# A change to a kernel

A Trainium2 kernel in raw Bass for eight cores. Each change is traced through the code before it is run; then its result is given, and at the end why.

## The inputs

From the reference program:

~~~python
D_MODEL = 1024
BATCH = 1
SEQ = 2048
DEPTH = 1
D_MIX = D_MODEL
D_CONV = D_MIX // 2
CONV_KERNEL = 31
D_GLA_V = D_MIX - D_CONV
D_GLA_K = D_GLA_V // 2
GLA_HEADS = 4
HEAD_K = D_GLA_K // GLA_HEADS
HEAD_V = D_GLA_V // GLA_HEADS
GATE_RANK = 16
GATE_TAU = 16.0
CHUNK = 64
D_FF = ((8 * D_MODEL + 3 * 256 - 1) // (3 * 256)) * 256
D_IN = 2 * D_CONV + 2 * D_GLA_K + 2 * D_GLA_V + GATE_RANK
EPS = 1e-6
kernel_name = "hybrid_conv_gla_adaln_block"
_drawn_inputs = setup_inputs
def setup_inputs(seed: int = 0) -> dict:
    key = jax.random.key(seed)
    ks = jax.random.split(key, 20)
    f32 = jnp.float32
    def nrm(k, shape, scale):
        return jax.random.normal(k, shape, f32) * scale
    return {
        "x": nrm(ks[0], (BATCH, SEQ, D_MODEL), 1.0),
        "c": nrm(ks[1], (BATCH, D_MODEL), 1.0),
        "w_ada": nrm(ks[2], (DEPTH, D_MODEL, 6 * D_MODEL), D_MODEL ** -0.5),
        "b_ada": nrm(ks[3], (DEPTH, 6 * D_MODEL), 0.02),
        "g_mix": 1.0 + nrm(ks[4], (DEPTH, D_MODEL), 0.02),
        "w_in": nrm(ks[5], (DEPTH, D_MODEL, D_IN), D_MODEL ** -0.5),
        "conv_w": nrm(ks[6], (DEPTH, CONV_KERNEL, D_CONV), CONV_KERNEL ** -0.5),
        "conv_b": nrm(ks[7], (DEPTH, D_CONV), 0.02),
        "ln_g": 1.0 + nrm(ks[8], (DEPTH, D_CONV), 0.02),
        "ln_b": nrm(ks[9], (DEPTH, D_CONV), 0.02),
        "w_a2": nrm(ks[10], (DEPTH, GATE_RANK, D_GLA_K), GATE_RANK ** -0.5),
        "b_a2": nrm(ks[11], (DEPTH, D_GLA_K), 0.02),
        "gla_norm_g": 1.0 + nrm(ks[12], (DEPTH, HEAD_V), 0.02),
        "w_out": nrm(ks[13], (DEPTH, D_MIX, D_MODEL), D_MIX ** -0.5),
        "g_ffn": 1.0 + nrm(ks[14], (DEPTH, D_MODEL), 0.02),
        "w_ffn_in": nrm(ks[15], (DEPTH, D_MODEL, 2 * D_FF), D_MODEL ** -0.5),
        "w_ffn_out": nrm(ks[16], (DEPTH, D_FF, D_MODEL), D_FF ** -0.5),
        "w_ada_final": nrm(ks[17], (D_MODEL, 2 * D_MODEL), D_MODEL ** -0.5),
        "b_ada_final": nrm(ks[18], (2 * D_MODEL,), 0.02),
        "g_final": 1.0 + nrm(ks[19], (D_MODEL,), 0.02),
    }
def setup_inputs(seed=0):
    import zlib
    import numpy as np
    out = dict(_drawn_inputs(seed))
    spreads = {}
    factors = {'g_mix': 4.868,
     'conv_b': 48.919,
     'ln_g': 64.0,
     'ln_b': 64.0,
     'b_a2': 8.0,
     'gla_norm_g': 8.0,
     'g_ffn': 15.584,
     'g_final': 9.499,
     'b_ada_final': 3.147}
    for name, (base, spread) in spreads.items():
        noise = np.random.default_rng([zlib.crc32(name.encode()), seed]).standard_normal(out[name].shape)
        drawn = base * np.exp(spread * noise) if base else spread * noise
        out[name] = __import__('jax').numpy.asarray(drawn.astype(out[name].dtype))
    for name, factor in factors.items():
        out[name] = (out[name] * factor).astype(out[name].dtype)
    return out
~~~

## The kernel

This version passes the check below. Parts that the changes do not touch are left out, as marked.

~~~python
from contextlib import ExitStack
import numpy as np
import concourse.bass as bass
from concourse import mybir
ALU = mybir.AluOpType
ACT = mybir.ActivationFunctionType
F32 = mybir.dt.float32
F32R = mybir.dt.float32r
U8 = mybir.dt.uint8
CORES = 8
P = 128
EPS = 1e-6
GATE_TAU = 16.0
C = 128
LEVELS = [64, 32, 16, 8, 4, 2, 1]
T, D = 2048, 1024
OWN = T // CORES
NCH = OWN // C
TAPS, DC = 31, 512
HALO = TAPS - 1
TH = HALO + OWN
KD = D // P
CT = DC // P
RANK, DK = 16, 256
KT = DK // P
HV, DV = 512, 128
# ... lines 27 to 30 left out
PT = (T - OWN) // P
KA = RANK + DK
A = KT * NCH
W = 1024
RAW = 5
SPLIT = 6
# ... lines 37 to 39 left out
L = range(len(LEVELS))
# ... lines 41 to 44 left out
FIRST = (["a", "k0", "k1", "q0", "q1"] + [f"{s}{j}" for j in range(CT) for s in ("cg", "cv")]
         + [f"v{i}" for i in range(4)])
EARLIER = [n for i in range(PT + 1) for n in [f"xt{i}"] * (i < PT) + [f"xn{i - 1}"] * (i > 0)]
GATES = [f"og{j}" for j in range(CT)]
WOUT = [f"wo{k}" for k in range(KD)]
FFN = [f"{s}{f}" for f in range(FT) for s in ("ga", "up", "dn")]
STREAM = FIRST + EARLIER + GATES + WOUT + FFN
LAG = 2
# ... lines 53 to 57 left out
    USED += ([f"ga{_f}", f"up{_f}"] if _f < FT else []) + ([f"dn{_f - 1}"] if _f else [])
# ... lines 59 to 68 stand in the diff
         + [(PLACE[f"xn{i}"] + RAW, s) for i in sorted(BESIDE_TILE) for s in BESIDE_TILE[i]]
         + [(PLACE["ga0"], s) for s in BESIDE_OUT]
         + [(PLACE[f"dn{f}"] + 3 + RAW, s) for f in sorted(BESIDE_FFN) for s in BESIDE_FFN[f]])
SUMS = [s for _, s in FREED]
# ... lines 73 to 84 stand in the diff
COL, NCOL = {}, 0
# ... lines 86 to 88 left out
class Line:
    def __init__(self, sem, names):
        self.sem, self.names, self.next = sem, list(names), 0
        self.at = {n: i + 1 for i, n in enumerate(self.names)}
    def done(self, instruction, name):
        assert self.names[self.next] == name, (self.names[self.next], name)
        self.next = (self.next + 1) % len(self.names)
        instruction.then_inc(self.sem, 1)
    def wait(self, engine, name, unit=0):
        value = unit * len(self.names) + self.at[name]
        if value > 0:
            engine.wait_ge(self.sem, value)
def build_program():
# ... lines 102 to 122 left out
    d_cw = dram("cw", [CT, P, W])
    d_u = dram("u_rows", [CT, P, TH + 1], kind="Internal")
# ... lines 125 to 132 left out
    with ExitStack() as ctx:
        def sem(name):
            return ctx.enter_context(nc.semaphore(name))
# ... lines 136 to 144 left out
            def restart(self, at=0):
                self.next = self.base + at
                return self
            def put(self, name, shape, dtype=F32):
                size = int(np.prod(shape)) * (1 if dtype == U8 else 4)
                t = nc.alloc_sbuf_tensor_at(name, [P, *shape], dtype, offset=base + self.next)
                self.next += (size + 31) // 32 * 32
                assert self.next <= self.limit, (name, self.next, self.limit)
                return t
# ... lines 154 to 156 left out
        ones = r.put("ones", [P])
# ... lines 158 to 160 left out
        valid = r.put("valid_sb", [PT])
        eps = r.put("eps", [1])
        cact = r.put("cact", [KD])
        mods = {name: r.put(name, [KD]) for name in ("m_sh1", "m_sc1", "m_sh2", "m_sc2", "gain1", "gain2")}
        e_ssq = r.put("e_ssq", [PT])
        e_rstd = r.put("e_rstd", [PT])
# ... lines 167 to 169 left out
        raw = Region(RAW * W * 4).put("raw", [RAW, W])
        hi = Region(SPLIT * W * 4).put("hi", [SPLIT, W], F32R)
        lo = Region(SPLIT * W * 4).put("lo", [SPLIT, W], F32R)
# ... lines 173 to 187 left out
        cb = r_xo.put("cb", [KA])
        e_at = r_xo.put("e_at", [C])
        e_la = r_xo.put("e_la", [2, DK])
        e_tmp = r_xo.put("e_tmp", [DK])
        e_ksum = r_xo.put("e_ksum", [DK])
# ... lines 193 to 197 left out
        u4 = [r_wka.put("u4a", [PARTS, TH - 2])]
        cw = [r_wka.put("cwa", [PARTS * GROUPS, STEP])]
        e_ka = r_wka.restart().put("e_ka", [2, KA])
        e_dec = r_wka.put("e_dec", [2, DK])
        e_hi = r_wka.put("e_hi", [2, DK], F32R)
        e_lo = r_wka.put("e_lo", [2, DK], F32R)
        sq = r_wka.restart().put("sq", [D])
# ... lines 205 to 213 left out
        r_lq = Region(28 * 1024)
        lev = r_lq.put("lev", [len(LEVELS), A * C])
        ql = r_lq.put("ql", [len(LEVELS), A, 2, C // 2])
# ... lines 217 to 229 stand in the diff
        r_g = Region(6 * A * C * 4)
        g_la = r_g.put("g_la", [A * C])
# ... lines 232 to 235 left out
        g_ecum = r_g.put("g_ecum", [A * C])
# ... lines 237 to 252 left out
        r_u = Region(CT * (TH + 1 + OWN) * 4)
# ... lines 254 to 259 stand in the diff
        la_lo = r_m.restart().put("la_lo", [2, DK], F32R)
        sog = r_m.restart().put("sog", [CT, OWN])
        r_s = Region(2 * OWN * 4)
        xrs = r_s.put("xrs", [TH])
        la_hi = r_s.restart().put("la_hi", [2, DK], F32R)
# ... lines 265 to 267 left out
        bank = [ctx.enter_context(nc.psum_tensor(f"bank{b}", [P, NM], F32)) for b in range(8)]
# ... lines 269 to 283 left out
        loaded = [sem(f"loaded{s}") for s in range(RAW)]
        ada0_in = [sem(f"ada0_in{s}") for s in range(SLOTS0)]
# ... lines 286 to 293 stand in the diff
        set_a = Line(sem("set_a"), ["cact", "later", "upto", "ones"])
        zero_p = Line(sem("zero_p"), ["u", "qd", "st", "ql"])
# ... lines 296 to 298 left out
        gain_v = Line(sem("gain_v"), ["sc1", "gain1"] + [f"sh1-{b}" for b in range(KD // 2)] + ["sh_bc", "cb", "sh2", "sc2", "gain2"])
# ... lines 300 to 305 left out
        wk_v = Line(sem("wk_v"), [f"lo{k}" for k in range(KD)])
        cb_p = Line(sem("cb_p"), ["cb"])
# ... lines 308 to 310 left out
        proj_v = Line(sem("proj_v"), [s + str(j) for j in range(CT) for s in ("uh", "cv")])
        og_a = Line(sem("og_a"), GATES)
        conv_p = Line(sem("conv_p"), [f"c{j}" for j in range(CT)])
        conv_a = Line(sem("conv_a"), [f"c{j}" for j in range(CT)])
        gl_p = Line(sem("gl_p"), ["z", "kn"] + [f"lev{l}" for l in L] + ["diag0", "diag1"])
        gl_a = Line(sem("gl_a"), ["abs", "exp", "ln", "qb0", "qb1", "ecum"] + [f"kdec{a}" for a in range(A)]
                    + ["lexp0", "lexp1", "kn"])
        gl_v = Line(sem("gl_v"), ["min", "la"] + [f"cum{a}" for a in range(A)]
# ... lines 319 to 325 stand in the diff
        e_e, e_aT, e_h, e_gh = sem("e_exp"), sem("e_aT"), sem("e_kdhi"), sem("e_gatehi")
        ev_g = Line(sem("ev_g"), ["min", "la"])
# ... lines 328 to 334 stand in the diff
                     + [n for m in LATE[3:] for n in [f"{m}-lo"] + [f"{m}-{h}" for h in range(2)]] + ["gf"])
        row_a = Line(sem("row_a"), LATE[3:])
        ln_p = Line(sem("ln_p"), ["mean", "v"])
        ln_v = Line(sem("ln_v"), ["c01", "c23", "sum"] + [f"d{j}" for j in range(CT)] + ["q01", "q23", "squares"]
# ... lines 339 to 342 left out
        s_a = Line(sem("s_a"), [f"t{k}" for k in range(KD)]
                   + ["s", "sq0", "sq1", "ln0", "rstd0", "ln1", "rstd1", "hi0", "hi1"])
        s_v = Line(sem("s_v"), [f"mt{k}" for k in range(KD)] + ["s1"]
                   + [f"{s}{n}" for n in range(NCH) for s in ("g", "sog", "y", "lo")])
        QUARTER = [(n, h) for n in range(NCH) for h in range(2)]
# ... lines 348 to 368 left out
        def through(engine, name):
            engine.wait_ge(used, RELEASED[name])
# ... lines 371 to 379 left out
        def _(sp):
            def stream(name):
# ... lines 382 to 384 left out
                sp.dma_start(raw[:, n % RAW], source(name)).then_inc(loaded[n % RAW], 16)
            def matrices(s):
                m, k = SUMS[s]
                if s >= 2:
# ... lines 389 to 412 stand in the diff
# ... lines 413 to 428 left out
            sp.dma_start(wka[:], d_wka).then_inc(wka_in, 16)
            for s in range(2):
                matrices(s)
# ... lines 432 to 445 stand in the diff
# ... lines 446 to 454 left out
        def _(pool):
            zero_p.done(pool.memset(u[:, :, TH:TH + 1], 0.0), "u")
            zero_p.done(pool.memset(qd[:], 0.0), "qd")
            xn_p.wait(pool, "ss3")
# ... lines 459 to 479 stand in the diff
                    if j:
                        pool.wait_ge(es_p, j)
                    pool.tensor_tensor(e_ksum[:], e_ksum[:], e_dec[:, j % 2], ALU.add).then_inc(es_p, 1)
# ... lines 483 to 490 left out
        def _(act):
            def first_part(name):
# ... lines 493 to 496 left out
                act.activation(hi[:, n % SPLIT], raw[:, n % RAW], ACT.Copy).then_inc(split_hi, 1)
            def earlier_rstd(i, part):
# ... lines 499 to 510 stand in the diff
                    e_sq.wait(act, "ln", i)
                    e_sq.done(act.activation(e_rstd[:, i:i + 1], e_rstd[:, i:i + 1], ACT.Exp, scale=-0.5), "rstd")
# ... lines 513 to 566 left out
            def own_levels(part):
                ls = slice(0, 4) if part == 0 else slice(4, len(LEVELS))
                gl_v.wait(act, f"subk{3 if part == 0 else L[-1]}")
                gl_a.done(act.activation(lev[:, ls], lev[:, ls], ACT.Exp), f"lexp{part}")
# ... lines 571 to 613 left out
            def earlier_gate(i):
                act.wait_ge(ep_z, i + 1)
                if i:
                    ev_g.wait(act, "la", i - 1)
                e_g.done(act.activation(e_tmp[:], bank[i % 2][:, 0:DK], ACT.Abs), "abs")
                e_g.wait(act, "abs", i)
                e_g.done(act.activation(e_tmp[:], e_tmp[:], ACT.Exp, scale=-1.0), "exp")
                e_g.wait(act, "exp", i)
                e_g.done(act.activation(e_tmp[:], e_tmp[:], ACT.Ln, bias=ones[:, 0:1]), "ln")
# ... lines 623 to 641 left out
            for part in range(2):
                earlier_rstd(0, part)
            for i in range(PT + LAG):
# ... lines 645 to 652 stand in the diff
# ... lines 653 to 656 left out
                if 1 <= i <= PT:
                    ev_g.wait(act, "la", j)
                    if j >= 2:
                        act.wait_ge(ep_r, j)
# ... lines 661 to 667 stand in the diff
                    act.wait_ge(ep_t, i + 1)
                    set_v.wait(act, "eaT")
# ... lines 670 to 675 stand in the diff
                        act.wait_ge(ev_lo, j - 1)
                        act.wait_ge(es_p, j - 1)
                    act.activation(e_dec[:, j % 2], bank[2][:, 0:DK], ACT.Exp).then_inc(e_e, 1)
# ... lines 679 to 699 left out
            def own_gate_out(j):
                through(act, f"og{j}")
                og_a.done(act.activation(sog[:, j], bank[j % 2][:, 0:OWN], ACT.Silu), f"og{j}")
# ... lines 703 to 706 left out
            s_p.wait(act, "ksum")
            through(act, f"xt{PT - 1}")
# ... lines 709 to 716 stand in the diff
            first_part("wo3")
            ln_v.wait(act, f"lo{CT - 1}")
# ... lines 719 to 725 stand in the diff
                first_part(f"wo{n + 4}")
# ... lines 727 to 774 left out
        def _(dve):
            def second_part(name):
                n = PLACE[name]
                dve.wait_ge(split_hi, n + 1)
                dve.tensor_tensor(lo[:, n % SPLIT], raw[:, n % RAW], hi[:, n % SPLIT].bitcast(F32),
                                  ALU.subtract).then_inc(split_lo, 1)
# ... lines 781 to 815 left out
                gain_v.done(dve.tensor_tensor(mods["m_sh1"][:, 2 * b:2 * b + 2], bank[1 + b][:, 0:2],
                                              vecs[:, COL["sh1"] + 2 * b:COL["sh1"] + 2 * b + 2], ALU.add), f"sh1-{b}")
# ... lines 818 to 820 left out
            for k in range(KD):
                h_a.wait(dve, f"hi{k}")
                gain_v.wait(dve, f"sh1-{k // 2}")
                h_v.done(dve.scalar_tensor_tensor(h_lo[:, k], xo[:, k], mods["m_sh1"][:, k:k + 1], h_hi[:, k].bitcast(F32),
                                                  ALU.add, ALU.subtract), f"lo{k}")
                if k % 2 and k // 2 + 2 < KD // 2:
                    own_shift(k // 2 + 2)
                if k == 1:
# ... lines 829 to 837 stand in the diff
            def fold(k0, k1):
                for k in range(k0, k1):
                    wk_a.wait(dve, f"hi{k}")
# ... lines 841 to 845 left out
                gain_v.done(dve.tensor_copy(cb[:], bank[7][:, 0:KA]), "cb")
# ... lines 847 to 884 left out
            def own_picks(l0, l1):
                if l0 == 0:
                    zero_p.wait(dve, "st")
                for l in range(l0, l1):
                    s = LEVELS[l]
                    gl_p.wait(dve, f"lev{l}")
                    if l:
                        gl_v.wait(dve, f"pick{l - 1}")
                    gl_v.done(dve.copy_predicated(pairs(st_all, s)[:, :, s:2 * s],
                                                  masks[:, l * NM:(l + 1) * NM].rearrange("p (r w) -> p r w", w=s),
                                                  bank[4 + (l + 2) % 4][:].rearrange("p (r w) -> p r w", w=s)), f"pick{l}")
            def own_diagonal():
                gl_v.wait(dve, f"pick{L[-1]}")
                for n in range(NCH):
                    gl_p.wait(dve, f"diag{n}")
                    gl_v.done(dve.copy_predicated(st[:, n].rearrange("p h t -> p (h t)"), masks[:, len(LEVELS) * NM:
                                                  (len(LEVELS) + 1) * NM], bank[5 + n][:]), f"pickd{n}")
# ... lines 902 to 926 left out
            def mask(l):
# ... lines 928 to 931 left out
                set_v.done(dve.tensor_copy(to, of.rearrange("p (a w) -> p a w", a=1).to_broadcast([P, NM // w, w])), f"mask{l}")
# ... lines 933 to 939 stand in the diff
# ... lines 940 to 943 left out
                if n in beside:
# ... lines 945 to 952 stand in the diff
# ... lines 953 to 977 left out
            def row_sum(to, name, h, b):
                dve.wait_ge(row_in[{"gt1": 0, "gt2": 1, "scf": 2, "shf": 3}[name]], 16)
                sum_p.wait(dve, f"{name}-{h}")
                row_v.done(dve.tensor_tensor(to[:, half(h)], b[:], to[:, half(h)], ALU.add), f"{name}-{h}")
            def second_gain():
                sum_p.wait(dve, "sc2")
                gain_v.done(dve.tensor_tensor(mods["m_sc2"][:], bank[3][:, 0:KD], vecs[:, COL["sc2"]:COL["sc2"] + KD], ALU.add), "sc2")
                gain_v.wait(dve, "sc2")
                gain_v.done(dve.scalar_tensor_tensor(mods["gain2"][:], mods["m_sc2"][:], 1.0,
# ... lines 987 to 1019 stand in the diff
                    second_part(f"og{i - PT + 1}")
# ... lines 1021 to 1066 stand in the diff
                s_v.wait(dve, f"g{n}")
# ... lines 1068 to 1070 left out
                s_v.done(dve.tensor_tensor(oy[:, n], bank[0 if n == 0 else 3][:], rs[:, n], ALU.mult), f"y{n}")
# ... lines 1072 to 1079 stand in the diff
                if step == 0:
# ... lines 1081 to 1129 left out
                ff_v.done(dve.tensor_tensor(act_lo[:, f % 2], af[:, f % 2], act_hi[:, f % 2].bitcast(F32), ALU.subtract), "lo")
# ... lines 1131 to 1163 left out
        def _(pe):
# ... lines 1165 to 1167 left out
            def free(ins, name):
                free.count += 1
                assert RELEASED[name] == free.count, name
                ins.then_inc(used, 1)
# ... lines 1172 to 1250 left out
            def own_diagonal():
                gl_a.wait(pe, "qb1")
                for n in range(NCH):
                    gl_v.wait(pe, f"pick{3 + n}")
                    for f in range(KT):
                        ins = pe.matmul(bank[5 + n][:, f * 2 * C:(f + 1) * 2 * C], fn(g_k[:], f, n),
                                        qd[:, f * NCH + n].rearrange("p e t -> p (e t)"), start=True, stop=True)
                    gl_p.done(ins, f"diag{n}")
            def second_shift():
                ada_v.wait(pe, f"sh2{KD - 1}")
# ... lines 1261 to 1268 stand in the diff
                    proj_a.wait(pe, f"cg{CT - 1}")
                else:
                    conv_a.wait(pe, f"c{j - 1}")
                for g in range(GROUPS):
                    for q in range(PARTS):
                        ins = pe.matmul(b[q * STEP:(q + 1) * STEP, j % 2 * OWN:(j % 2 + 1) * OWN], cw[buf][:, q * GROUPS + g],
# ... lines 1275 to 1281 stand in the diff
                    for m in range(NCH):
# ... lines 1283 to 1296 left out
            def earlier_project(i):
# ... lines 1298 to 1303 left out
                else:
                    for name in PROJ[-4:]:
                        if PROJ.index(name) % 4 == i % 4:
                            (proj_v if name in BY_V else proj_a).wait(pe, name)
                c = [slice(k * P, (k + 1) * P) for k in range(KD)]
# ... lines 1309 to 1315 stand in the diff
                    set_a.wait(pe, "upto")
# ... lines 1317 to 1324 left out
            def earlier_turn(i):
                pe.wait_ge(ev_ka, i + 1)
                pe.transpose(bank[i % 2][:, KA:KA + P], e_ka[:, i % 2, 0:P], eye[:]).then_inc(ep_t, 1)
            def earlier_gate(i):
                pe.wait_ge(e_aT, i + 1)
                if i == 0:
                    set_v.wait(pe, "eaT")
                pe.matmul(bank[i % 2][:, 0:DK], e_at[0:RANK + 1, :], a2[0:RANK + 1, :], start=True, stop=True).then_inc(ep_z, 1)
            def earlier_update(i, part):
# ... lines 1334 to 1338 left out
                for k in range(part * KD // 2, (part + 1) * KD // 2):
                    c = slice(k * P, (k + 1) * P)
                    for n, (x_part, k_part) in enumerate(((hi, e_hi), (hi, e_lo), (lo, e_hi))):
                        ins = pe.matmul(m_bank[k], x_part[:, s, c], k_part[:, i % 2], start=i == n == k % 2 == 0,
# ... lines 1343 to 1353 stand in the diff
                    if name != "gt2":
                        row_v.wait(pe, f"{LATE[LATE.index(name) - 1]}-1")
                    set_a.wait(pe, "ones")
                    pe.matmul(b[:], ones_r[:], p_hi[:, half(h)], start=True, stop=False)
                    ins = pe.matmul(b[:], ones_r[:], p_lo[:, half(h)], start=False, stop=True)
                sum_p.done(ins, f"{name}-{h}")
# ... lines 1360 to 1366 stand in the diff
                    ln_p.done(pe.matmul(bank[3][:, OWN:2 * OWN], ones[:], csq[0], start=True, stop=True), "v")
            def gate(j):
                s = made(f"og{j}")
                if j < 2:
                    ev_g.wait(pe, "min", PT - 2 + j)
                else:
                    og_a.wait(pe, f"og{j - 2}")
                c = [slice(k * P, (k + 1) * P) for k in range(KD)]
# ... lines 1375 to 1388 stand in the diff
                    gate(i - PT)
                if i == PT + 1:
# ... lines 1391 to 1415 stand in the diff
# ... lines 1416 to 1422 left out
            for h in range(HEADS):
                f, r = head(h)
# ... lines 1425 to 1431 stand in the diff
                    ln_v.wait(pe, f"lo{k}")
                else:
                    s_v.wait(pe, f"lo{n}")
                y_hi, y_lo = (yc_hi, yc_lo) if k < CT else (yg_hi, yg_lo)
                return three(out_bank[n][h][:], [(y_hi[:, k % CT, chunk(n)], y_lo[:, k % CT, chunk(n)],
                                                  hi[:, s, half(h)], lo[:, s, half(h)])], start=k == 0, stop=k == KD - 1)
            def attend(n):
# ... lines 1439 to 1445 stand in the diff
                    ln_a.wait(pe, "ln")
# ... lines 1447 to 1454 left out
            def attention_squares(n):
# ... lines 1456 to 1458 left out
                else:
# ... lines 1460 to 1474 stand in the diff
                    if (n, h) == QUARTER[-1]:
# ... lines 1476 to 1542 left out
    cw = np.zeros((CT, SHIFTS, STEP, PARTS, GROUPS, STEP), np.float32)
# ... lines 1544 to 1577 left out
    before = np.concatenate([np.zeros((T - OWN, D), x.dtype), x], axis=0)
    maps = []
    for core in range(CORES):
        own = x[core * OWN:(core + 1) * OWN]
        earlier = before[core * OWN:core * OWN + PT * P].reshape(PT, P, D)[::-1]
# ... lines 1583 to 1592 left out
~~~

## The check

Each version is built for the chip and then run in the instruction-level simulator with its race detector on. The run must end, and the outputs must be finite and agree with the reference within bounds. A version can fail by a data race, a semaphore race, a deadlock, NaN or inf, wrong values, a read of memory that it has not written, or a refusal by the build. The simulator fills memory that was never written with NaN and refuses most reads of bytes that still belong to an earlier tile. The race detector takes semaphore waits and drains, with what follows from them, as order. Queue order serves between TensorE's matmuls and transposes, except in the row-tile case below; on another engine it does not order a compute instruction's write after an earlier compute instruction's read, whatever the distance. It also counts as data races, when nothing orders them, two engines on one PSUM bank and 32-partition quadrant, reads included; two matmuls from different row tiles of one tiling mode into one bank and quadrant; and two Pool instructions in which different Q7 cores both read or both write the same 16 partitions, the cores being counted from each operand's start partition. A wait on an engine's compute instruction covers its earlier compute instructions. Most reads of SBUF or PSUM bytes last written under another tensor's name are refused, padding included.

## Change 1, to the kernel above

~~~diff
--- before.py
+++ after.py
@@ -59,10 +59,10 @@
 PLACE = {name: n for n, name in enumerate(STREAM)}
 RELEASED = {name: n + 1 for n, name in enumerate(USED)}
 LATE = ["sh2", "sc2", "gt1", "gt2", "scf", "shf"]
-BESIDE_OWN = ({0: [("sh2", 0), ("sh2", 1)], 7: [("sh2", 7)]} | {n: [("sh2", n + 1)] for n in range(1, 6)}
-              | {n: [("sc2", n - 11)] for n in range(11, 17)})
-GT1_LATE = 1
-BESIDE_TILE = {2: [("sc2", 6)], 3: [("sc2", 7)]} | {i: [("gt1", i - 4)] for i in range(4, 4 + KD - GT1_LATE)}
+BESIDE_OWN = {n: [("sh2", k)] for k, n in enumerate((0, 1, 4, 6, 7, 9, 11, 13))}
+GT1_LATE = 2
+BESIDE_TILE = ({1: [("sc2", 0)], 2: [("sc2", 1)], 3: [("sc2", 2), ("sc2", 3)], 4: [("sc2", 4)], 5: [("sc2", 5), ("sc2", 6)],
+                7: [("sc2", 7)], 9: [("gt1", 0), ("gt1", 1)], 10: [("gt1", 2)], 12: [("gt1", 3), ("gt1", 4)], 13: [("gt1", 5)]})
 BESIDE_OUT = [("gt1", k) for k in range(KD - GT1_LATE, KD)]
 BESIDE_FFN = {m * 6 + j: [(LATE[3 + m], 2 * j), (LATE[3 + m], 2 * j + 1)] for m in range(3) for j in range(KD // 2)}
 FREED = ([(n + AHEAD + RAW, s) for n in sorted(BESIDE_OWN) for s in BESIDE_OWN[n]]
@@ -73,12 +73,11 @@
 GROUPS, PARTS = 8, 4
 SHIFTS = 4
 STEP = P // SHIFTS
-CONV_AFTER = {"v0": 0, "v2": 1}
-CONV_TILE = {1: 2, 2: 3}
-CONV_NORM = {5: -1, 8: 0, 10: 1, 13: 2}
-ROWS_OUT = {14: 0, 16: 1, 18: 2, 20: 3}
-ROWS_BACK = {15: 0, 17: 1, 23: 2, 25: 3}
-WV_AFTER = ["xn3", "xn5", "xn7", "xn9"]
+CONV_AFTER = {"cg3": 0, "v1": 1}
+CONV_TILE = {2: 2, 3: 3}
+CONV_BUFFER = [0, 0, 1, 2]
+SUM_TILE = 8
+WV_AFTER = ["xn5", "xn7", "xn9", "xn10"]
 WV_PART = KD // len(WV_AFTER)
 VECS = [("c", KD), ("sh1", KD), ("sc1", KD), ("sh2", KD), ("sc2", KD), ("g_mix", KD), ("g_ffn", KD), ("conv_b", CT),
         ("ln_g", CT), ("ln_b", CT), ("gla_g", 1)]
@@ -217,13 +216,15 @@
         ada0 = r_lq.restart().put("ada0", [SLOTS0, D])
         acc0 = r_lq.put("acc0", [2, D])
         sh_bc = r_lq.restart().put("sh_bc", [KD, P])
-        u4.append(r_lq.restart(7744).put("u4b", [PARTS, TH - 2]))
-        cw.append(r_lq.put("cwb", [PARTS * GROUPS, STEP]))
+        r_lq.restart()
+        for n in "bc":
+            u4.append(r_lq.put(f"u4{n}", [PARTS, TH - 2]))
+            cw.append(r_lq.put(f"cw{n}", [PARTS * GROUPS, STEP]))
         wv = r_lq.restart().put("wv_sb", [KD, HV])
         yc_hi = r_lq.put("yc_hi", [CT, OWN], F32R)
         yc_lo = r_lq.put("yc_lo", [CT, OWN], F32R)
         gt1 = r_lq.put("gt1", [D])
-        e_sqo = r_lq.restart(KD * HV * 4).put("e_sqo", [D])
+        e_sqo = r_lq.restart(KD * HV * 4 + D * 4).put("e_sqo", [D])
         rows = r_lq.restart().put("rows_sb", [4, D])
         r_qd = Region(4096)
         qd = r_qd.put("qd", [A, 2, C])
@@ -254,6 +255,7 @@
         u = r_u.put("u", [CT, TH + 1])
         conv = r_u.put("conv", [CT, OWN])
         csq = r_u.restart().put("csq", [CT, OWN])
+        e_sq0 = r_u.restart().put("e_sq0", [D])
         x1 = r_u.restart().put("x1", [NCH, D])
         r_m = Region((len(LEVELS) + 1) * NM)
         masks = r_m.put("masks_sb", [(len(LEVELS) + 1) * NM], U8)
@@ -286,8 +288,8 @@
         ada_in = [sem(f"ada_in{s}") for s in range(2)]
         row_in = [sem(f"row_in{s}") for s in range(5)]
         xown_in = sem("xown_in")
-        rows_out = sem("rows_out")
-        rows_back = [sem(f"rows_back{s}") for s in range(2)]
+        rows_out = [sem(f"rows_out{j}") for j in range(CT)]
+        rows_back = [sem(f"rows_back{b}") for b in range(3)]
         out_done = sem("out_done")
         split_hi, split_lo, used = (sem(n) for n in ("split_hi", "split_lo", "used"))
         set_v = Line(sem("set_v"), ["ones", "eps", "aT"] + [f"mask{l}" for l in range(len(LEVELS) + 1)] + ["eaT", "ksum"])
@@ -319,7 +321,7 @@
                     + [f"{s}{l}" for l in L for s in ("subq", "subk")] + ["kd"]
                     + [f"{s}{l}" for l in L for s in ("qa", "qb", "k")] + [f"pick{l}" for l in L]
                     + ["pickd0", "pickd1"])
-        qd_p = Line(sem("qd_p"), ["qd"])
+        qd_v = Line(sem("qd_v"), ["qd"])
         ep_t, ep_z, ep_r = (sem(f"ep_{n}") for n in ("turned", "gate", "sums"))
         e_sq = Line(sem("e_sq"), ["sq", "ln", "rstd"])
         e_g = Line(sem("e_g"), ["abs", "exp", "ln"])
@@ -328,7 +330,7 @@
         es_p = sem("es_ksum")
         ev_ka = sem("ev_ka")
         ev_k = sem("ev_k")
-        ev_lo, ep_gl = sem("ev_kdlo"), sem("ep_gatelo")
+        ev_lo, ev_gl = sem("ev_kdlo"), sem("ev_gatelo")
         ada_v = Line(sem("ada_v"), [f"{m}{k}" for m, k in SUMS])
         sum_p = Line(sem("sum_p"), ["sh2", "sc2"] + [f"{m}-{h}" for m in LATE[2:] for h in range(2)])
         row_v = Line(sem("row_v"), [f"gt1-{h}" for h in range(2)]
@@ -389,24 +391,6 @@
                     before = SUMS[s - 2]
                     ada_v.wait(sp, f"{before[0]}{before[1]}")
                 sp.dma_start(ada[:, s % 2], d_ada[2 + LATE.index(m), k]).then_inc(ada_in[s % 2], 16)
-            def rows_away(j):
-                proj_v.wait(sp, f"cv{j}")
-                zero_p.wait(sp, "u")
-                sp.dma_start(d_u[j], u[:, j]).then_inc(rows_out, 16)
-            def rows_again(j):
-                b = j // 2
-                if j == 0:
-                    wk_v.wait(sp, f"lo{KD - 1}")
-                    cb_p.wait(sp, "cb")
-                elif j == 2:
-                    gl_p.wait(sp, f"lev{L[-1]}")
-                else:
-                    conv_p.wait(sp, f"c{j - 1}")
-                sp.dma_start(cw[b][:].rearrange("p a m -> p (a m)"), d_cw[j]).then_inc(rows_back[b], 16)
-                sp.wait_ge(rows_out, 16 * (j + 1))
-                for s in range(SHIFTS):
-                    sp.dma_start(u4[b][s * STEP:(s + 1) * STEP], d_u[j].rearrange("(q c) t -> c q t", q=PARTS)[:, :, s:s + TH - 2]
-                                 ).then_inc(rows_back[b], 16)
             sp.dma_start(vecs[:], d_vecs).then_inc(vecs_in, 16)
             sp.dma_start(xo[:], d_xo).then_inc(xo_in, 16)
             for m, name in enumerate(M01):
@@ -432,14 +416,8 @@
             following = 2
             for n in range(RAW, len(STREAM)):
                 stream(STREAM[n])
-                if n in ROWS_OUT:
-                    rows_away(ROWS_OUT[n])
-                if n in ROWS_BACK:
-                    rows_again(ROWS_BACK[n])
                 if STREAM[n] in WV_AFTER:
-                    gl_p.wait(sp, f"lev{L[-1]}")
-                    if STREAM[n] != WV_AFTER[0]:
-                        conv_p.wait(sp, f"c{CT - 1}")
+                    conv_p.wait(sp, f"c{CT - 1}")
                     part = WV_AFTER.index(STREAM[n])
                     k = slice(part * WV_PART, (part + 1) * WV_PART)
                     sp.dma_start(wv[:, k], d_wv[:, k]).then_inc(wv_in, 16)
@@ -459,21 +437,35 @@
             zero_p.done(pool.memset(st[:], 0.0), "st")
             m0_p.wait(pool, f"sh1-{KD // 2 - 1}")
             zero_p.done(pool.memset(ql[:], 0.0), "ql")
+            def rows_away(j):
+                proj_v.wait(pool, f"uh{j}")
+                proj_v.wait(pool, f"cv{j}")
+                zero_p.wait(pool, "u")
+                pool.dma_start(d_u[j], u[:, j]).then_inc(rows_out[j], 16)
+            def rows_again(j):
+                b = CONV_BUFFER[j]
+                if j == 0:
+                    wk_v.wait(pool, f"lo{KD - 1}")
+                    cb_p.wait(pool, "cb")
+                elif j == 1:
+                    conv_p.wait(pool, "c0")
+                else:
+                    gl_p.wait(pool, f"lev{L[-1]}")
+                pool.dma_start(cw[b][:].rearrange("p a m -> p (a m)"), d_cw[j]).then_inc(rows_back[b], 16)
+                pool.wait_ge(rows_out[j], 16)
+                for s in range(SHIFTS):
+                    pool.dma_start(u4[b][s * STEP:(s + 1) * STEP], d_u[j].rearrange("(q c) t -> c q t", q=PARTS)[:, :, s:s + TH - 2]
+                                   ).then_inc(rows_back[b], 16)
+            rows_away(0)
+            rows_again(0)
+            rows_away(1)
+            rows_away(2)
+            rows_again(1)
+            rows_away(3)
+            rows_again(2)
+            rows_again(3)
             set_v.wait(pool, "ksum")
             for i in range(PT + LAG):
-                if 1 <= i <= PT:
-                    j = i - 1
-                    pool.wait_ge(e_gh, i)
-                    if j == 0:
-                        gl_v.wait(pool, f"pick{L[-1]}")
-                    if j >= 2:
-                        pool.wait_ge(ep_r, j)
-                    pool.tensor_tensor(la_lo[:, j % 2], e_la[:, j % 2], la_hi[:, j % 2].bitcast(F32), ALU.subtract).then_inc(ep_gl, 1)
-                if i == 1:
-                    gl_p.wait(pool, "diag1")
-                    gl_a.wait(pool, "ecum")
-                    qd_p.done(pool.tensor_tensor(qd[:], qd[:], g_ecum[:].rearrange("p (a o t) -> p a o t", a=A, o=1)
-                                                 .to_broadcast([P, A, 2, C]), ALU.mult), "qd")
                 if 2 <= i:
                     j = i - 2
                     pool.wait_ge(ev_k, j + 1)
@@ -499,12 +491,12 @@
                 n = PLACE[f"xn{i}"]
                 if part == 0:
                     act.wait_ge(loaded[n % RAW], 16 * (n // RAW + 1))
-                    if i < 2:
-                        through(act, STREAM[n - 1 - SPLIT])
-                    elif i == 2:
+                    if i == 0:
+                        for j in range(CT):
+                            act.wait_ge(rows_out[j], 16)
+                    elif i == 4:
                         gl_p.wait(act, f"lev{L[-1]}")
-                    squares = hi[:, (n - 1) % SPLIT] if i < 2 else e_sqo[:]
-                    e_sq.done(act.activation(squares, raw[:, n % RAW], ACT.Square, accum_out=e_ssq[:, i:i + 1]), "sq")
+                    e_sq.done(act.activation(e_sq0[:] if i < 4 else e_sqo[:], raw[:, n % RAW], ACT.Square, accum_out=e_ssq[:, i:i + 1]), "sq")
                 else:
                     e_sq.wait(act, "sq", i)
                     e_sq.done(act.activation(e_rstd[:, i:i + 1], e_ssq[:, i:i + 1], ACT.Ln, scale=1.0 / D, bias=eps[:]), "ln")
@@ -645,8 +637,8 @@
                 j = i - 1
                 if i - 1 in CONV_TILE:
                     conv_out(CONV_TILE[i - 1])
-                if i in (9, 12):
-                    conv_norm((9, 12).index(i))
+                if i in (7, 10):
+                    conv_norm((7, 10).index(i))
                 if i == 2:
                     gl_p.wait(act, f"lev{L[-1]}")
                     act.dma_start(gt1[:], d_rows[0]).then_inc(row_in[0], 16)
@@ -661,7 +653,7 @@
                     act.activation(la_hi[:, j % 2], e_la[:, j % 2], ACT.Copy).then_inc(e_gh, 1)
                 for name in {PT - 1: ["og0"], PT: ["og1", "og2"]}.get(i, []):
                     first_part(name)
-                if i + 1 < PT:
+                if 1 < i and i + 1 < PT:
                     for part in range(2):
                         earlier_rstd(i + 1, part)
                 if i < PT:
@@ -670,6 +662,9 @@
                     if i:
                         act.wait_ge(ep_z, i)
                     act.activation(e_at[0:RANK, :], bank[i % 2][0:RANK, KA:KA + C], ACT.Copy).then_inc(e_aT, 1)
+                if i < 2:
+                    for part in range(2):
+                        earlier_rstd(i + 1, part)
                 if 1 <= i <= PT:
                     act.wait_ge(ep_r, i)
                     if j >= 2:
@@ -709,8 +704,9 @@
             for k in range(KD):
                 s_a.done(act.activation(mt[:, k], bank[2][:, 0:DK], ACT.Copy, scale=mods["m_sh1"][:, k:k + 1]), f"t{k}")
             first_part("wo0")
+            own_gate_out(2)
             first_part("wo1")
-            own_gate_out(2)
+            own_gate_out(3)
             first_part("wo2")
             s_p.wait(act, "kv")
             s_a.done(act.activation(state0[:], bank[2][:, 0:KT * DV].rearrange("p (f v) -> p f v", f=KT), ACT.Copy), "s")
@@ -719,7 +715,6 @@
             act.dma_start(x1[:], d_xown.rearrange("n p d -> p n d")).then_inc(xown_in, 16)
             for i in range(4):
                 act.dma_start(rows[:, i], d_rows[1 + i]).then_inc(row_in[1 + i], 16)
-            own_gate_out(3)
             for n in range(NCH):
                 s_p.wait(act, f"o{n}")
                 s_a.done(act.activation(rs[:, n], bank[0 if n == 0 else 3][:], ACT.Square), f"sq{n}")
@@ -829,9 +824,8 @@
                     second_part(STREAM[1])
             second_part(STREAM[2])
             def shift_columns():
-                for k in range(KD):
-                    ins = dve.tensor_scalar(sh_bc[:, k], ones[:], mods["m_sh1"][:, k:k + 1], None, ALU.mult)
-                gain_v.done(ins, "sh_bc")
+                gain_v.done(dve.tensor_copy(sh_bc[:], mods["m_sh1"][:].rearrange("p (k o) -> p k o", o=1).to_broadcast([P, KD, P])),
+                            "sh_bc")
             def second_shift():
                 sum_p.wait(dve, "sh2")
                 gain_v.done(dve.tensor_tensor(mods["m_sh2"][:], bank[7][:, 0:KD], vecs[:, COL["sh2"]:COL["sh2"] + KD], ALU.add), "sh2")
@@ -933,7 +927,7 @@
             beside = {0: shift_columns, 2: lambda: fold(0, 4), 3: lambda: (own_gate(), fold(4, KD), shift_products()),
                       4: lambda: own_subtract(0, 2), 5: lambda: own_subtract(2, 4), 7: lambda: own_subtract(4, 6),
                       8: lambda: (own_subtract(6, 7), own_kd()), 9: lambda: own_levels(0, 2),
-                      10: lambda: (own_levels(2, 4), second_shift()), 12: lambda: own_levels(4, 6), 13: lambda: own_levels(6, 7)}
+                      10: lambda: own_levels(2, 4), 12: lambda: own_levels(4, 6), 13: lambda: own_levels(6, 7), 16: second_shift}
             for n, name in enumerate(FIRST):
                 if STREAM[n + AHEAD] in FIRST + ["xt0"]:
                     second_part(STREAM[n + AHEAD])
@@ -945,8 +939,9 @@
                     beside[n]()
                 if 5 <= n < 5 + len(LEVELS) + 1:
                     mask(n - 5)
-            set_v.done(dve.memset(e_at[0:RANK + 1, :], 1.0), "eaT")
-            set_v.done(dve.memset(e_ksum[:], 0.0), "ksum")
+                if n == 13:
+                    set_v.done(dve.memset(e_at[0:RANK + 1, :], 1.0), "eaT")
+                    set_v.done(dve.memset(e_ksum[:], 0.0), "ksum")
             def conv_norm(step):
                 if step == -1:
                     conv_a.wait(dve, f"c{CT - 1}")
@@ -987,33 +982,72 @@
                                                      vecs[:, COL["g_ffn"]:COL["g_ffn"] + KD], ALU.add, ALU.mult), "gain2")
             def earlier_gate(i):
                 gate = e_la[:, i % 2]
+                e_g.wait(dve, "abs", i)
                 if i >= 2:
-                    dve.wait_ge(ep_gl, i - 1)
-                e_g.wait(dve, "abs", i)
+                    dve.wait_ge(ev_gl, i - 1)
                 ev_g.done(dve.tensor_scalar(gate, bank[i % 2][:, 0:DK], 0.0, 1.0 / GATE_TAU, ALU.min, ALU.mult), "min")
                 e_g.wait(dve, "ln", i)
                 ev_g.wait(dve, "min", i)
                 ev_g.done(dve.scalar_tensor_tensor(gate, e_tmp[:], -1.0 / GATE_TAU, gate, ALU.mult, ALU.add), "la")
-            for i in range(PT + LAG):
+            def earlier_gate_rest(i):
+                dve.wait_ge(e_gh, i + 1)
+                if i >= 2:
+                    dve.wait_ge(ep_r, i)
+                dve.tensor_tensor(la_lo[:, i % 2], e_la[:, i % 2], la_hi[:, i % 2].bitcast(F32), ALU.subtract).then_inc(ev_gl, 1)
+            def earlier_keys(i):
+                e_sq.wait(dve, "rstd", i)
+                through(dve, f"xt{i}")
+                if i >= 2:
+                    dve.wait_ge(ev_k, i - 1)
+                    dve.wait_ge(ep_t, i - 1)
+                if i == 0:
+                    gain_v.wait(dve, "cb")
+                    conv_p.wait(dve, "c1")
+                dve.scalar_tensor_tensor(e_ka[:, i % 2], bank[i % 2][:, 0:KA], e_rstd[:, i:i + 1], cb[:],
+                                         ALU.mult, ALU.add).then_inc(ev_ka, 1)
+            def earlier_decayed(j):
+                dve.wait_ge(e_e, j + 1)
+                dve.wait_ge(ev_ka, j + 1)
+                dve.scalar_tensor_tensor(e_dec[:, j % 2], e_ka[:, j % 2, RANK:KA], valid[:, j:j + 1], e_dec[:, j % 2],
+                                         ALU.mult, ALU.mult).then_inc(ev_k, 1)
+            def earlier_rest(j):
+                dve.wait_ge(e_h, j + 1)
+                dve.wait_ge(ev_k, j + 1)
+                if j >= 2:
+                    through(dve, f"xn{j - 2}")
+                dve.scalar_tensor_tensor(e_lo[:, j % 2], e_dec[:, j % 2], e_rstd[:, j:j + 1], e_hi[:, j % 2].bitcast(F32),
+                                         ALU.mult, ALU.subtract).then_inc(ev_lo, 1)
+            def carried_queries():
+                gl_p.wait(dve, "diag1")
+                gl_a.wait(dve, "ecum")
+                qd_v.done(dve.tensor_tensor(qd[:], qd[:], g_ecum[:].rearrange("p (a o t) -> p a o t", a=A, o=1)
+                                            .to_broadcast([P, A, 2, C]), ALU.mult), "qd")
+            earlier_keys(0)
+            second_part("xt1")
+            own_picks(0, 3)
+            earlier_gate(0)
+            own_picks(3, 4)
+            earlier_gate_rest(0)
+            second_part("xn0")
+            earlier_keys(1)
+            own_picks(4, 5)
+            earlier_decayed(0)
+            second_part("xt2")
+            own_picks(5, len(LEVELS))
+            earlier_rest(0)
+            own_diagonal()
+            second_part("xn1")
+            for m, k in BESIDE_TILE[1]:
+                vector_step(m, k)
+            for i in range(2, PT + LAG):
                 j = i - 1
-                if 2 <= i <= PT:
+                if i <= PT:
                     earlier_gate(j)
+                    earlier_gate_rest(j)
+                if i < PT:
+                    earlier_keys(i)
                 if i + 1 < PT:
                     second_part(f"xt{i + 1}")
-                if i < PT:
-                    e_sq.wait(dve, "rstd", i)
-                    through(dve, f"xt{i}")
-                    if i >= 2:
-                        dve.wait_ge(ev_k, i - 1)
-                        dve.wait_ge(ep_t, i - 1)
-                    if i == 0:
-                        gain_v.wait(dve, "cb")
-                    dve.scalar_tensor_tensor(e_ka[:, i % 2], bank[i % 2][:, 0:KA], e_rstd[:, i:i + 1], cb[:],
-                                             ALU.mult, ALU.add).then_inc(ev_ka, 1)
-                if i == 0:
-                    own_picks(0, len(LEVELS))
-                    earlier_gate(0)
-                    own_diagonal()
                 if i == PT - 1:
                     second_part(f"xn{i}")
                 if i in (PT - 1, PT):
@@ -1021,46 +1055,46 @@
                 elif i == PT + 1:
                     second_part("og2")
                     second_part("og3")
-                if 1 <= i <= PT:
-                    dve.wait_ge(e_e, j + 1)
-                    dve.wait_ge(ev_ka, j + 1)
-                    dve.scalar_tensor_tensor(e_dec[:, j % 2], e_ka[:, j % 2, RANK:KA], valid[:, j:j + 1], e_dec[:, j % 2],
-                                             ALU.mult, ALU.mult).then_inc(ev_k, 1)
+                if i <= PT:
+                    earlier_decayed(j)
                 if i < PT - 1:
                     second_part(f"xn{i}")
+                if i <= PT:
+                    earlier_rest(j)
                 for m, k in BESIDE_TILE.get(i, []):
                     vector_step(m, k)
-                if 1 <= i <= PT:
-                    dve.wait_ge(e_h, j + 1)
-                    dve.wait_ge(ev_k, j + 1)
-                    if j >= 2:
-                        through(dve, f"xn{j - 2}")
-                    dve.scalar_tensor_tensor(e_lo[:, j % 2], e_dec[:, j % 2], e_rstd[:, j:j + 1], e_hi[:, j % 2].bitcast(F32),
-                                             ALU.mult, ALU.subtract).then_inc(ev_lo, 1)
-                if i == 6:
+                if i == 4:
+                    conv_norm(-1)
+                elif i == 6:
+                    conv_norm(0)
+                elif i == 8:
+                    conv_norm(1)
+                    carried_queries()
+                elif i == 9:
                     second_gain()
-                if i in CONV_NORM:
-                    conv_norm(CONV_NORM[i])
+                elif i == 11:
+                    conv_norm(2)
             through(dve, f"xn{PT - 1}")
             for k in range(KD):
                 s_a.wait(dve, f"t{k}")
                 s_v.done(dve.scalar_tensor_tensor(mt[:, k], m_bank[k], mods["gain1"][:, k:k + 1], mt[:, k], ALU.mult, ALU.add), f"mt{k}")
             second_part("wo0")
+            conv_norm(3)
             second_part("wo1")
-            conv_norm(3)
+            second_part("wo2")
             s_p.wait(dve, "kv")
             s_a.wait(dve, "s")
             for f in range(KT):
                 ins = dve.scalar_tensor_tensor(state1[:, f], state0[:, f], g_ecum[:, (f * NCH + 1) * C - 1:(f * NCH + 1) * C],
                                                bank[2][:, (KT + f) * DV:(KT + f + 1) * DV], ALU.mult, ALU.add)
             s_v.done(ins, "s1")
-            second_part("wo2")
             second_part("wo3")
-            second_part("wo4")
             for m, k in BESIDE_OUT:
                 vector_step(m, k)
+            second_part("wo4")
+            second_part("wo5")
             for n in range(NCH):
-                second_part(f"wo{5 + n}")
+                second_part(f"wo{6 + n}")
                 s_a.wait(dve, f"rstd{n}")
                 s_v.done(dve.tensor_scalar(rs[:, n], rs[:, n], vec("gla_g"), HEAD_K ** -0.5, ALU.mult, ALU.mult), f"g{n}")
                 og_a.wait(dve, f"og{CT - 1}")
@@ -1072,8 +1106,8 @@
                 s_a.wait(dve, f"hi{n}")
                 s_v.done(dve.tensor_tensor(yg_lo[:, :, chunk(n)], oy[:, n].rearrange("p (h t) -> p h t", h=HEADS),
                                            yg_hi[:, :, chunk(n)].bitcast(F32), ALU.subtract), f"lo{n}")
-                row_sum(gt1, "gt1", n, bank[1])
-            second_part("wo7")
+            for h in range(2):
+                row_sum(gt1, "gt1", h, bank[1 + h])
             second_part("ga0")
             second_part("up0")
             def residual(line, gains, n, h, step):
@@ -1261,8 +1295,8 @@
                 gain_v.wait(pe, "cb")
                 column_sum(bank[7], pacc, sum_p, "sh2")
             def convolve(j):
-                b, buf = bank[6 if j < 2 else 3], j // 2
-                pe.wait_ge(rows_back[buf], 16 * (SHIFTS + 1) * (j % 2 + 1))
+                b, buf = bank[6 if j < 2 else 3], CONV_BUFFER[j]
+                pe.wait_ge(rows_back[buf], 16 * (SHIFTS + 1) * (2 if j == 1 else 1))
                 if j == 0:
                     gain_v.wait(pe, "gain1")
                 elif j == 2:
@@ -1275,7 +1309,7 @@
                                         u4[buf][:, q, SHIFTS * g:SHIFTS * g + OWN], start=g == 0, stop=g == GROUPS - 1,
                                         skip_group_check=True)
                 conv_p.done(ins, f"c{j}")
-            beside = {2: own_gate, 3: shift_products, 10: second_shift, 12: own_kn}
+            beside = {2: own_gate, 3: shift_products, 12: own_kn, 15: second_shift}
             for n, name in enumerate(FIRST):
                 if name[0] == "v":
                     s, i = made(name), int(name[1])
@@ -1309,7 +1343,7 @@
                 ins = three(b[:, 0:KA], [(hi[:, s, c[k]], lo[:, s, c[k]], wk_hi[:, k], wk_lo[:, k]) for k in range(KD)])
                 free(ins, f"xt{i}")
             def earlier_decays(i):
-                pe.wait_ge(ep_gl, i + 1)
+                pe.wait_ge(ev_gl, i + 1)
                 if i:
                     pe.wait_ge(e_e, i)
                 else:
@@ -1343,11 +1377,11 @@
                                         stop=i == PT - 1 and n == 2, skip_group_check=True)
                 return ins
             def row_sum(name, h, b):
-                if h:
+                if h and name != "gt1":
                     row_v.wait(pe, f"{name}-0")
                 if name == "gt1":
                     ada_v.wait(pe, f"{name}{KD - 1}")
-                    s_a.wait(pe, "ln0")
+                    s_a.wait(pe, f"ln{h}")
                     ins = pe.matmul(b[:], ones[:], pacc[:, half(h)], start=True, stop=True)
                 else:
                     row_v.wait(pe, f"{name}-lo")
@@ -1360,7 +1394,6 @@
             def conv_norm(step):
                 if step == 0:
                     ln_v.wait(pe, "sum")
-                    gain_v.wait(pe, "gain2")
                     ln_p.done(pe.matmul(bank[3][:, 0:OWN], ones[:], crs[:], start=True, stop=True), "mean")
                 else:
                     ln_v.wait(pe, "squares")
@@ -1375,14 +1408,21 @@
                 free(three(bank[j % 2][:, 0:OWN], [(hi[:, s, c[k]], lo[:, s, c[k]], h_hi[:, k, HALO:TH], h_lo[:, k, HALO:TH])
                                                    for k in range(KD)]), f"og{j}")
             earlier_project(0)
-            for l in L:
-                own_level(l)
-                if l == 2:
-                    earlier_turn(0)
-                if l == 5:
-                    earlier_gate(0)
+            own_level(0)
+            own_level(1)
+            earlier_turn(0)
+            own_level(2)
+            earlier_gate(0)
+            own_level(3)
+            earlier_project(1)
+            earlier_decays(0)
+            own_level(4)
+            earlier_turn(1)
+            own_level(5)
+            earlier_gate(1)
+            own_level(6)
             own_diagonal()
-            for i in range(1, PT + LAG):
+            for i in range(2, PT + LAG):
                 if i < PT:
                     earlier_project(i)
                 else:
@@ -1391,25 +1431,24 @@
                     pe.wait_ge(es_p, PT)
                     pe.wait_ge(e_e, PT)
                     s_p.done(pe.matmul(bank[2][:, 0:DK], ones[:], e_ksum[:], start=True, stop=True), "ksum")
-                if i >= LAG:
-                    earlier_update(i - LAG, 0)
+                if i in CONV_TILE:
+                    convolve(CONV_TILE[i])
+                earlier_update(i - LAG, 0)
                 if i < PT:
                     earlier_turn(i)
                 if i <= PT:
                     earlier_decays(i - 1)
-                if i >= LAG:
-                    free(earlier_update(i - LAG, 1), f"xn{i - LAG}")
+                free(earlier_update(i - LAG, 1), f"xn{i - LAG}")
                 if i < PT:
                     earlier_gate(i)
-                if i in CONV_TILE:
-                    convolve(CONV_TILE[i])
-                if i == 4:
+                if i in (5, 9):
+                    conv_norm((5, 9).index(i))
+                if i == SUM_TILE:
                     ada_v.wait(pe, f"sc2{KD - 1}")
-                    conv_a.wait(pe, f"c{CT - 1}")
+                    ln_v.wait(pe, f"d{CT - 1}")
                     column_sum(bank[3], pacc, sum_p, "sc2")
-                if i in (7, 11):
-                    conv_norm((7, 11).index(i))
             gate(2)
+            gate(3)
             s_v.wait(pe, f"mt{KD - 1}")
             pe.wait_ge(wv_in, 16 * len(WV_AFTER))
             def head(h):
@@ -1425,7 +1464,6 @@
                 ins = pe.matmul(bank[2][r, (KT + f) * DV:(KT + f + 1) * DV], kn[:, f * NCH, r], vn[:, 0, h * DV:(h + 1) * DV],
                                 start=True, stop=True)
             s_p.done(ins, "kv")
-            gate(3)
             def project_out(k, n, h):
                 s = made(f"wo{k}")
                 if k < CT:
@@ -1439,7 +1477,7 @@
                 b = bank[0 if n == 0 else 3]
                 if n == 0:
                     s_a.wait(pe, "s")
-                    qd_p.wait(pe, "qd")
+                    qd_v.wait(pe, "qd")
                     og_a.wait(pe, "og2")
                 else:
                     s_v.wait(pe, "s1")
@@ -1460,15 +1498,15 @@
                     s_v.wait(pe, "s1")
                 s_p.done(pe.matmul(bank[1 if n == 0 else 2][:], ones[:], rs[:, n], start=True, stop=True), f"ss{n}")
             for k in range(CT):
+                for n, h in QUARTER:
+                    ins = project_out(k, n, h)
+                free(ins, f"wo{k}")
                 if k < NCH:
                     attend(k)
                 if 1 <= k <= NCH:
                     attention_squares(k - 1)
-                for n, h in QUARTER:
-                    ins = project_out(k, n, h)
-                free(ins, f"wo{k}")
-                if k >= NCH:
-                    row_sum("gt1", k - NCH, bank[1])
+            for h in range(2):
+                row_sum("gt1", h, bank[1 + h])
             for n, h in QUARTER:
                 for k in range(CT, KD):
                     ins = project_out(k, n, h)
~~~

### Trace

1. The hunks, in diff order.
 - Tables: sh2, sc2 and gt1 summing steps move between tiles, and `GT1_LATE` becomes 2.
 - Convolution tables: `CONV_AFTER`, `CONV_TILE`, `CONV_BUFFER`, `SUM_TILE = 8`. `CONV_NORM`, `ROWS_OUT` and `ROWS_BACK` go.
 - r_lq: u4b/cwb at 0, new u4c/cwc, e_sqo moved by 4096 bytes. r_u: new e_sq0 over u.
 - Semaphores: `rows_out` per j, three `rows_back`, `qd_p` to `qd_v`, `ep_gl` to `ev_gl`.
 - SP loses the row DMAs and Pool gains them; Pool loses la_lo and qd, and DVE gains both.
 - ACT: Square outputs, conv_norm at 7 and 10, later first rstd, gate outputs reordered.
 - DVE: one-copy `shift_columns`, second_shift at 16, split picks, conv_norm at 4, 6, 8, 11, second_gain at 9, row_sum into banks 1 and 2.
 - PE: convolve buffers, second_shift at 15, conv_norm at 5 and 9 without the gain2 wait, sc2 column sum at 8 in bank 3, interleaved levels, gates and output projections reordered.

2. Summing steps. The new tables list sh2 0..7 in order, sc2 0..7 in order, and gt1 0..5, with `BESIDE_OUT` giving 6 and 7. The last sh2 step is at n = 13, ahead of PE's second_shift at 15. The last sc2 step is in DVE tile 7, and PE waits for `sc2{KD - 1}` in tile 8. The sequence agrees with `LATE`.

3. r_lq in bytes. One u4 is 4·284·4 = 4544 and one cw is 32·32·4 = 4096, so buffers b and c end at 17280 of 28672. They lie over lev (0 to 14336) and part of ql. Both fills come after `gl_p.wait(pool, f"lev{L[-1]}")`; rows_again(3) follows rows_again(2) on Pool's queue, so it issues after that wait too. wv loads wait for `c3`. gt1 at 24576 is clear of cwc. e_sqo now spans 20480 to 24576, over yc_lo; its first use, i = 4, waits for lev6. DVE's conv_norm(3) comes after the loop, where rstd 13 has been waited for. Whether an earlier step writes yc_lo stands in omitted lines.

4. Does e_sq0 overwrite u while a DMA reads it? u holds 4·287·4 = 4592 bytes and e_sq0 takes the first 4096. ACT waits `act.wait_ge(rows_out[j], 16)` for all four j first. The Trainium skill says that the full 16 means all of the DMA's data has landed, so its reads have ended. conv starts beyond u and is untouched. csq shares the start, but DVE's conv_norm(-1) at i = 4 follows earlier_keys(4), which waits for rstd 4, after all e_sq0 writes. This closes.

5. Can Pool's row chain hang? rows_away(0) needs uh0 and cv0; rows_again(0) needs wk_v lo7 and cb. rows_away(1) and (2) need cv1 and cv2; rows_again(1) needs c0. PE issues convolve(0) after cg3, with `rows_back[0] >= 80`, which is one cw load and four shifts. rows_away(3) needs cv3, which comes behind convolve(0) on PE and so needs rows_again(0), but nothing of Pool behind it. convolve(1) wants 160 on `rows_back[0]`, two rounds of 80; round two begins only after c0, so no count mixes in-flight rounds. c2 and c3 each want 80 on their own semaphore. No cycle appears.

6. la_lo on DVE: write j waits for `e_gh >= j + 1`, and for `ep_r >= j` when j ≥ 2, before reuse of the slot. earlier_gate(j) waits `ev_gl >= j - 1` before e_la's slot is rewritten. The dropped pick wait for la_lo over masks deserves a check: la_lo is 2·256·4 = 2048 bytes and masks 8·512 = 4096 bytes, both at the start of r_m, so la_lo[0] covers mask levels 0 and 1 and la_lo[1] levels 2 and 3. On DVE, earlier_gate_rest(0) follows own_picks(0, 4), and own_picks waits for each prior pick, so picks 0 to 2 are complete; masks 0 and 1 are free. la_lo[1] comes at i = 2, after pick6 has been waited for in own_diagonal. This closes.

7. set_v order: masks run from n = 5 to 12, then eaT and ksum at 13, as in the Line. sh_bc is one DVE copy with a broadcast view of m_sh1, whose eight columns have been waited for through `sh1-{k // 2}`. Both are legal.

8. second_shift on DVE is now last in FIRST and reads bank 7. Does own_level(1), which writes bank 7, wait for it? own_level's waits are left out, so this does not decide.

9. Bank 3 after the removed wait. The old order was the sc2 column sum in tile 4, second_gain on DVE at 6, then PE's conv_norm(0) at 7 behind `gain_v.wait(pe, "gain2")`. That wait put DVE's read of bank 3 ahead of both mean and v. The new PE order is mean in tile 5; in tile 8 `ln_v.wait(pe, f"d{CT - 1}")`, then `column_sum(bank[3], pacc, sum_p, "sc2")`; and in tile 9 conv_norm(1).

10. The step-1 branch is complete in print: `ln_v.wait(pe, "squares")`, then `pe.matmul(bank[3][:, OWN:2 * OWN], ones[:], csq[0], ...)`. On DVE, second_gain stands at i = 9: it waits for `sum_p` "sc2" and reads `bank[3][:, 0:KD]`. Question: is that read ordered with PE's v in tile 9?

11. Could "squares" come after second_gain? In ln_v it follows d0..d3, which PE takes before the sc2 sum. If DVE made it only in step 2 at i = 11, DVE would need tile-10 results from PE while PE sat in tile 9; in the former table too, step 2 at 13 lay behind PE's tile 11. So squares belongs to step 1, at i = 8, or earlier, before second_gain in program order. A wait on it covers no DVE instruction of i = 9.

12. The other waits of PE in tile 9 before v: project(9) on the split xt9 and on ev_g "min" of tile 7, update(7) on operands of tile 7, turn(9) on `ev_ka >= 10`, decays(8) on `ev_gl >= 9` and `e_e >= 8`, gate(9) on `e_aT >= 10`. On DVE, ev_ka 10 and ev_gl 9 come in earlier_keys(9) and earlier_gate_rest(8), at the head of i = 9. After them come second_part(xt10), earlier_decayed(8), second_part(xn9), earlier_rest(8), the gt1 steps 0 and 1, and only then second_gain. ACT's e_aT 10 hangs on PE's turn. No chain reaches back from second_gain to v.

13. In the other direction, second_gain waits only for sc2, issued in tile 8 before v. v therefore may run before, during or after the read of the sc2 sum. The columns are disjoint, 0..7 against 256..511, but both touch all four quadrants of bank 3. The Trainium skill's PSUM page says that a TensorE write and a VectorE read of one bank and quadrant collide even at disjoint columns. The pair is unordered whatever the timing.

14. Remaining places: gt1 halves in banks 1 and 2 wait for `ln0` and `ln1`; state readers of bank 2 precede through s1 and the ss1 chain. `qd_v` is awaited by attend(0) after carried_queries at i = 8, behind diag1 and ecum.

15. Weighing: no certain hang, overlap or space fault emerged in print. The unordered pair on bank 3 in tile 9, DVE's second_gain against PE's v matmul, holds on every schedule, since the gain2 wait that used to order it is gone. The forecast is a data race reported as a PSUM bank conflict.

Verdict before the run: it fails with a data race (chance of passing: 7 in 100).

### Result

The version failed with a data race.

~~~text
PsumBankConflict: PSUM bank conflict (core 0): DVE READ(bank3) and the earlier PE WRITE(bank3) both use PSUM bank 3, partitions 0-31, and nothing orders them: the earlier instruction is PE instruction #1062 and engine DVE is only synchronized with PE instructions through #1048.
Prior Instruction I-4306 :  PE Matmult out=[dt.float32@bank3_set+256:[[512, 128], [1, 256]]] in=[dt.float32@csq_138_set:[[1024, 128], [1, 256]], dt.float32@ones_45_set:[[128, 128], [1, 128]]] start_tensor_calc=True stop_tensor_calc=True tile_size=(128, 128) tile_position=(0, 0)  update:S[ln_p]++1
Current Instruction I-2378 : DVE TensorTensor out=[dt.float32@m_sc2_55_set:[[8, 128], [1, 8]]] in=[dt.float32@bank3_set:[[512, 128], [1, 8]], dt.float32@vecs_sb_43_set+32:[[69, 128], [1, 8]]] op=AluOpType.add  update:S[gain_v]++1
~~~

## Trying a fix

Steps 9 to 13 found it. I-4306, PE #1062, is the v matmul at bank3+256; I-2378 is second_gain's DVE read of columns 0 to 7. DVE is ordered only through PE #1048. A repair can make PE's v wait for gain_v "sc2", the increment on that read.

~~~diff
--- before.py
+++ after.py
@@ -1398,4 +1398,5 @@
                 else:
                     ln_v.wait(pe, "squares")
+                    gain_v.wait(pe, "sc2")
                     ln_p.done(pe.matmul(bank[3][:, OWN:2 * OWN], ones[:], csq[0], start=True, stop=True), "v")
             def gate(j):
~~~

The read itself carries the "sc2" increment, so v follows it. In tile 9, PE issues the projection, update, decay and gate work before v, and what DVE needs ahead of second_gain comes from that work or earlier, so no cycle shows in print. The mean precedes the sc2 sum behind d3. The remaining risk is a later fault hidden by this one, chiefly DVE taking wo6 before g0 when ACT's place for wo6 is left out. Chance of passing: 80 in 100.

The patched version passed the check.

The pass confirms that PE's wait for `gain_v` "sc2" closes the pair and that the deadlock over wo6, which the forecast left open because ACT's place for it is not printed, does not occur; the patched version was not run on a chip. The patch cures the fault. It holds the v matmul back until second_gain's read is done, and keeps all of the change. No hunk was tested alone.

## Why change 1 failed

Two engines may not be left unordered on one PSUM bank and 32-partition quadrant, reads included. The check states that rule. Before the change, `gain_v.wait(pe, "gain2")` in PE's conv_norm step 0 put second_gain's read ahead of both LayerNorm sums. With the mean now before the sc2 sum, the wait has its place in step 1, and "sc2" is enough because the reading instruction raises it.

Moving PE's step to tile 10 would also order the pair, through `earlier_turn(10)` and its wait for `ev_ka`. It would not do alone: ACT's conv_norm at the head of tile 10 likely waits for v, while PE's `earlier_gate(10)`, ahead of v, needs ACT's later `e_aT`. ACT's step would have to move as well.

On a chip the fault would show if the two overlapped: the PSUM page reports an error status and mostly wrong data for readers. How often they would overlap is not run.

The trace in hindsight. Steps 9 to 13 decided it, naming the exact pair. Step 10 says step 1 is "complete in print", which holds. Step 13's "whatever the timing" is sound for the order; actual overlap on a chip is not run. Step 3 left a write of yc_lo open, step 8 own_level's waits, and step 11 inferred the place of "squares" from omitted lines. The patched version keeps `e_sqo`'s place and second_shift at 16, and its pass raises no complaint against either in the simulator. Step 11's guess fits the message, where v was already written when DVE read.

To carry over. When a change moves a reduction that shares a PSUM bank with another, or drops a wait on its evacuation, check that every access by another engine to that bank and quadrant is ordered before or after the evacuating read, directly or through other waits, even at disjoint columns.
